# A change to a kernel

A Trainium2 kernel in raw Bass. Each change is traced through the code before it is run; then its result is given, and at the end why.

## The inputs

From the reference program:

~~~python
D_MODEL = 1024
BATCH = 1
SEQ = 256
DEPTH = 1
DEC_BATCH = 8
DEC_SEQ = 1
PAST_LEN = 2048
PAGE_SIZE = 128
MLA_HEADS = 8
Q_LORA = 256
KV_LORA = 128
QK_NOPE = 128
QK_ROPE = 64
V_HEAD = 128
ROPE_THETA = 10000.0
ATTN_SCALE = (QK_NOPE + QK_ROPE) ** -0.5
Q_BLOCK = 128
GLA_HEADS = 4
GLA_DK = 128
GLA_DV = 256
GLA_RANK = 16
GLA_TAU = 16.0
GLA_CHUNK = 64
N_MEM = 256
MEM_HEADS = 4
MEM_HEAD_DIM = 128
N_EXPERTS = 32
TOP_K = 4
D_FF = 1024
SWIGLU_LIMIT = 7.0
SWIGLU_ALPHA = 1.702
EPS = 1e-6
MLA_V_WIDTH = MLA_HEADS * V_HEAD
GLA_K_WIDTH = GLA_HEADS * GLA_DK
GLA_V_WIDTH = GLA_HEADS * GLA_DV
MEM_WIDTH = MEM_HEADS * MEM_HEAD_DIM
IN_SPLITS = (Q_LORA, KV_LORA, QK_ROPE, GLA_K_WIDTH, GLA_K_WIDTH, GLA_V_WIDTH, GLA_V_WIDTH, GLA_RANK, D_MODEL, D_MODEL)
D_IN = Q_LORA + KV_LORA + QK_ROPE + 2 * GLA_K_WIDTH + 2 * GLA_V_WIDTH + GLA_RANK + 2 * D_MODEL
kernel_name = "hybrid_mla_gla_moe_decode_step"
~~~

The reference program's inputs, by name, type and shape:

~~~text
x_prompt: float32 [1, 256, 1024]
x_sample: float32 [8, 1, 1024]
cache_kv_latent: float32 [1, 160, 128, 128]
cache_k_rope: float32 [1, 160, 128, 64]
state_gla: float32 [1, 8, 4, 128, 256]
cache_mem_k: float32 [1, 8, 256, 4, 128]
cache_mem_v: float32 [1, 8, 256, 4, 128]
page_table: int32 [8, 16]
mem_prompt: float32 [1, 256, 1024]
g_attn: float32 [1, 1024]
w_in: float32 [1, 1024, 5584]
g_q: float32 [1, 256]
g_kv: float32 [1, 128]
w_uq: float32 [1, 256, 1536]
w_uk: float32 [1, 128, 8, 128]
w_uv: float32 [1, 128, 8, 128]
w_a2: float32 [1, 16, 512]
b_a: float32 [1, 512]
g_gla: float32 [1, 256]
w_o_mla: float32 [1, 1024, 1024]
w_o_gla: float32 [1, 1024, 1024]
w_out: float32 [1, 1024, 1024]
g_mem: float32 [1, 1024]
w_mk: float32 [1, 1024, 512]
w_mv: float32 [1, 1024, 512]
g_cross: float32 [1, 1024]
w_mq: float32 [1, 1024, 512]
w_mo: float32 [1, 512, 1024]
g_ffn: float32 [1, 1024]
w_router: float32 [1, 1024, 32]
b_router: float32 [1, 32]
w_gate_up: float32 [1, 32, 1024, 2048]
b_gate_up: float32 [1, 32, 2048]
w_down: float32 [1, 32, 1024, 1024]
b_down: float32 [1, 32, 1024]
g_final: float32 [1024]
~~~

## The kernel

This version passes the check below. Parts that the changes do not touch are left out, as marked.

~~~python
from contextlib import ExitStack
import numpy as np
import concourse.bass as bass
from concourse import mybir
ALU = mybir.AluOpType
ACT = mybir.ActivationFunctionType
F32 = mybir.dt.float32
I32 = mybir.dt.int32
U32 = mybir.dt.uint32
AX = mybir.AxisListType.X
P = 128
D = 1024
KC = D // P
PROMPT, SAMPLE = 256, 8
T = PROMPT + SAMPLE
TILES = [(0, 128), (128, 128), (256, 8)]
H_MLA, NOPE, ROPE, LORA = 8, 128, 64, 128
H_GLA, DK, DV, CH = 4, 128, 256, 64
NCH = PROMPT // CH
H_MEM, NMEM = 4, 256
NE, TOPK, DFF = 32, 4, 1024
CAP = 64
SEATS = CAP - SAMPLE
MAX_PASS = -(-PROMPT // SEATS)
# ... lines 25 to 34 left out
GAINS = {"g_attn": 0, "g_mem": 8, "g_cross": 16, "g_ffn": 24, "g_final": 32, "g_q": 40, "g_kv": 42, "g_gla": 43, "b_a": 45}
# ... lines 36 to 41 left out
N_CONST = sum(n for _, n in CONSTS.values())
KEPT = CONSTS["before"][0] + CONSTS["before"][1]
A_NORMED, A_TABLE = 19840, 19840 + KC * T
A_SMALL = A_TABLE + N_CONST - KEPT
MOE_END = 13352
ARENA = MOE_END + 3 * SLOT
assert A_SMALL + 896 + 1024 <= ARENA
def constants():
# ... lines 50 to 78 left out
    pick = np.zeros((8, 8, 32), f)
    for b in range(8):
        pick[b, b] = 1
    put("pick", pick.reshape(8, 256))
# ... lines 83 to 89 stand in the diff
       + ["ga"] + EARLY[0:2] + [f"la{h}" for h in range(4)]
       + [n for h in range(8) for n in EARLY[2 + 2 * h:4 + 2 * h] + AT_UNIT.get(h, []) + [f"att{h}"]]
# ... lines 92 to 101 left out
TURN = (["gains0", "gains1", "uk0", "uk1"] + [f"m{c}" for c in range(8)]
# ... lines 103 to 107 left out
TI = {n: i for i, n in enumerate(TURN)}
# ... lines 109 to 120 left out
def build(nc, ins, outs, consts, gains):
# ... lines 122 to 126 left out
    with ctx:
        sems = {}
        def S(name):
            if name not in sems:
                sems[name] = ctx.enter_context(nc.semaphore("s_" + name))
            return sems[name]
        def sb(name, n, dt=F32, p=P):
            return ctx.enter_context(nc.sbuf_tensor(name, [p, n], dt))
        B = [ctx.enter_context(nc.psum_tensor(f"bank{i}", [P, 512], F32)) for i in range(8)]
# ... lines 136 to 142 left out
        A = sb("arena", ARENA)
        normed = A[:, A_NORMED:A_NORMED + KC * T]
        table = A[:, A_TABLE:A_TABLE + N_CONST - KEPT]
        whole = sb("npass", 4, I32)
# ... lines 147 to 149 left out
        ident, ones = con("ident"), con("ones")
        def slot(n):
            if n < RING_SLOTS:
                return ring[:, n * SLOT:(n + 1) * SLOT]
            o = {6: MOE_END, 7: 0, 8: MOE_END + SLOT, 9: MOE_END + 2 * SLOT}[n]
            return A[:, o:o + SLOT]
        def view(o, n, b=None):
            v = A[:, o:o + n]
            return v if b is None else v.rearrange("p (a b) -> p a b", b=b)
        X = ring[:, 4 * SLOT:6 * SLOT]
# ... lines 160 to 162 left out
        h_T = resid[:].rearrange("p (c t) -> p c t", t=T)
        n_T = normed.rearrange("p (c t) -> p c t", t=T)
# ... lines 165 to 170 stand in the diff
            v = view(o[0], n, b)
            o[0] += n
# ... lines 173 to 188 left out
        own_lat, own_rope = (view(18480 + 256 * i, 256).rearrange("p (b k) -> p b k", k=32) for i in range(2))
# ... lines 190 to 206 left out
        def turned(eng, name):
            eng.wait_ge(turn_sem(name), TI[name] // 2 + 1)
        def lin_done(eng, name):
            eng.wait_ge(S("product_out"), LI[name] + 1)
# ... lines 211 to 217 left out
        def w_ready(eng, name):
            n = RI[name]
            eng.wait_ge(S(f"slot{RING_SLOT[n]}_loaded"), 16 * (len(before_in_slot(n)) + 1))
        x_tok = xview(0, 3072, D)
# ... lines 222 to 225 left out
        X_BANK = [B[i] for i in (0, 1, 2, 3, 7, 4, 5, 6)]
        row_sums = view(14806, 5)
        square_junk = [view(a, 1024) for a in (8384, 9408, 16432, 17456, 11520)]
        lat = [xview(1024 * i, 1024, 128) for i in range(4)]
# ... lines 230 to 236 left out
        gqT, gkT = view(15408, 1056, T), view(15408 + 1056, 1056, T)
        gla, gb = view(2048, 1056, T), view(2048 + 1056, 1056, T)
        gvT = big5
        q_pairs, q_turned = view(6272, 4 * T, T), view(11552, 4 * T, T)
        ge, gtmp = view(17520, 1056, T), xview(4096, 1056, T)
        states = view(2048, 4096).rearrange("p (h c v) -> p h c v", h=H_GLA, c=NCH)
        q_wide = view(18816, 1024).rearrange("p (h b k) -> p h b k", h=H_GLA, k=32)
        o_smp = xview(5152, 256)
        st_buf = [view(2048 + 1024 * i, 1024, DV) for i in range(4)]
# ... lines 246 to 259 stand in the diff
                return [(v_tok[:, c, 512 * g:512 * g + 512], P, (0, 512))]
            return [(vs_tok[32 * g:32 * g + SAMPLE, :], SAMPLE, (0, 512))]
        o_tok = view(12608, 2048, D)
# ... lines 263 to 275 left out
        xshift, xsum, xinv = (view(2560 + 16 * i, 10) for i in range(3))
# ... lines 277 to 289 left out
        wselT = moe_buf(T)
# ... lines 291 to 297 left out
        y_rows = moe_buf(1024)
# ... lines 299 to 312 left out
        def hn_part(i):
            tt, g = ROWS[i]
            n = TILES[tt][1]
            src = row_bank(i)[0:n, :].rearrange("t (p k) -> t k p", k=KC)
# ... lines 317 to 320 left out
        def _(sp):
# ... lines 322 to 328 left out
            for half in range(2):
                for name, w, at in (("gv", w_in, C_GV), ("gg", w_in, C_GG), ("zm", w_in, C_ZM), ("zg", w_in, C_ZG),
                                    ("om", w_o_mla, 0), ("og", w_o_gla, 0), ("wo", w_out, 0)):
# ... lines 332 to 343 stand in the diff
                sp.dma_start(into(RING_SLOT[n], nk, cols), src).then_inc(S(f"slot{RING_SLOT[n]}_loaded"), 16)
                if name == "in_a":
                    sp.dma_start(m_tok, mem_prompt[0].rearrange("(t p) d -> p t d", p=P)).then_inc(S("mem_loaded"), 16)
                    sp.dma_start(table, consts[:, KEPT:]).then_inc(S("const_loaded"), 16)
                    sp.dma_start(wuk, w_uk[0].rearrange("r h n -> r (h n)")).then_inc(S("uk_loaded"), 16)
            def load_expert(n, rows, used=None):
                if used is not None:
                    sp.wait_ge(S(f"slot{n}_used"), used)
                sp.dma_start(slot(n).rearrange("p (c n) -> p c n", n=rows.shape[-1]), rows).then_inc(S(f"slot{n}_loaded"), 16)
            def gate_up_of(e, j):
                if isinstance(e, int):
                    return w_gate_up[0, e].rearrange("(p c) n -> p c n", p=P)[:, 2 * j:2 * j + 2, :]
                return w_gate_up[0, bass.ds(e, 1)].rearrange("o (p c) n -> p (o c) n", p=P)[:, 2 * j:2 * j + 2, :]
# ... lines 357 to 366 left out
            def loads_of_pass(p):
# ... lines 368 to 390 left out
                for i, n in enumerate(LAST_DOWN_SLOT):
                    sp.wait_ge(S(f"slot{n}_used"), p * (NE // 2 + 1) + NE // 2)
                    sp.dma_start(slot(n)[:, 0:2 * D].rearrange("p (c n) -> p c n", n=D), down_of(NE - 1, i // 2)[:, 2 * (i % 2):2 * (i % 2) + 2, :])\
                        .then_inc(S(f"slot{n}_loaded"), 16)
# ... lines 395 to 397 left out
            lin_full(sp, last_reader[1])
            load_expert(1, gate_up_of(0, 1))
            lin_full(sp, last_reader[2])
            load_expert(2, gate_up_of(0, 2))
            lin_full(sp, "xs")
            load_expert(6, gate_up_of(0, 3))
# ... lines 404 to 414 stand in the diff
                load_expert(DOWN_SLOT[h], down_of(0, h))
            loads_of_pass(0)
            sp.wait_ge(S("npass"), 1)
            npass = sp.value_load(whole[0:1, 0:1], min_val=1, max_val=MAX_PASS)
            with sp.If(npass > 1):
# ... lines 420 to 424 left out
            sp.wait_ge(S(f"slot{DOWN_SLOT[0]}_used"), npass * N_DOWN)
            r = GAINS["g_final"]
            sp.dma_start(g_rows, gains[r:r + KC, :].rearrange("(o c) p -> o (c p)", o=1).to_broadcast([P, D])).then_inc(S("g_rows"), 16)
            for tt, (t0, n) in enumerate(TILES):
                dst = y_prompt[0, t0:t0 + n, :] if tt < 2 else y_sample[:, 0, :]
                sp.wait_ge(S("y_rows_out"), tt + 1)
                if tt == 2:
                    sp.wait_ge(S("rstd"), 10)
                sp.dma_start(dst, y_tok[0:n, tt, :]).then_inc(S("y_stored"), 16)
            sp.wait_ge(S("y_stored"), 48)
        @block.gpsimd
        def _(pool):
            pool.dma_start(pages[0:16, 0:8].bitcast(I32), page_table.rearrange("b j -> j b"), allow_slow_non_contiguous=True)\
                .then_inc(S("pages_loaded"), 16)
            pool.wait_ge(S("x_loaded"), 48)
# ... lines 440 to 442 left out
            pool.dma_start(b_r[:], b_router.to_broadcast([P, NE])).then_inc(S("small_loaded"), 16)
# ... lines 444 to 450 stand in the diff
                off = bass.IndirectOffsetOnAxis(ap=idx[:, n // 4 % 2, 4 * (n // 8) + j:4 * (n // 8) + j + 1], axis=0)
                pool.indirect_dma_start(lat[j].rearrange("p a b -> p (a b)"), None, lat_rows, off).then_inc(S(f"lat{j}"), 16)
# ... lines 453 to 455 left out
            pool.wait_ge(S("turn_full"), TI["m7"] + 1)
            for n in range(16):
# ... lines 458 to 460 left out
                if n == 7:
                    turned(pool, "ckvt")
                    turned(pool, "krt")
                    for tt, (t0, m) in enumerate(TILES):
                        dl = o_lat_p[0, 0, t0:t0 + m, :] if tt < 2 else o_lat_s[0, :, 0, :]
                        dr = o_rope_p[0, 0, t0:t0 + m, :] if tt < 2 else o_rope_s[0, :, 0, :]
                        pool.dma_start(dl, ckv_tok[0:m, tt, :]).then_inc(S("stored"), 16)
                        pool.dma_start(dr, kr_tok[0:m, tt, :]).then_inc(S("stored"), 16)
            for n in range(16):
# ... lines 470 to 474 left out
                if n == 3:
                    for tt in range(2):
                        turned(pool, f"mkt{tt}")
                        pool.dma_start(o_memk_p[0, 0, tt * P:(tt + 1) * P].rearrange("p h d -> p (h d)"), mk_tok[tt]).then_inc(S("mem_k_stored"), 16)
# ... lines 479 to 493 stand in the diff
            pool.dma_start(o_state_p[0, 0].rearrange("h k v -> k h v"), states[:, :, NCH - 1, :]).then_inc(S("state_p_out"), 16)
# ... lines 495 to 498 left out
            pool.wait_ge(S("turn_full"), TI["xk7_0"] + 1)
# ... lines 500 to 502 left out
            pool.wait_ge(S("y_rows"), 4)
            pool.dma_start(y_rows[0:32, :], b_down[0]).then_inc(S("b_down"), 16)
            for j in range(4):
                pool.dma_start(b_gu[32 * j:32 * j + 32, :], b_gate_up[0, :, 512 * j:512 * j + 512]).then_inc(S("b_gate_up"), 16)
            pool.wait_ge(S("stored"), 16 * 7)
# ... lines 508 to 510 left out
        def _(pe):
# ... lines 512 to 522 left out
            def turn(name, parts):
                assert TURN[order[1]] == name, name
                order[1] += 1
                i = TI[name]
                if i >= 2:
                    pe.wait_ge(turn_sem(name), i // 2)
                for at, src in parts:
                    k, m = src.shape[0], src.shape[-1]
                    r = src.base_partition()
                    mm = nc.tensor.transpose(turn_bank(name)[0:m, at:at + k], src, ident[r:r + k, r:r + k])
                mm.then_inc(S("turn_full"), 1)
            def norm(k, src, nchunk, width, groups=1):
                pe.wait_ge(S("squares"), squares_before(k) + 1)
                for g in range(groups):
                    for c in range(nchunk):
                        mm = nc.tensor.matmul(B[4 + g][:, 0:width], ones, src[:, (g * nchunk + c) * width:(g * nchunk + c + 1) * width],
                                              start=(c == 0), stop=(c == nchunk - 1))
                mm.then_inc(S("square_sums"), 1)
            def norm_chunk(k, c, width=T):
                pe.wait_ge(S("squares"), squares_before(k) + c + 1)
                mm = nc.tensor.matmul(B[4][:, 0:width], ones, squares[:, c * width:(c + 1) * width], start=(c == 0), stop=(c == KC - 1))
                if c == KC - 1:
                    mm.then_inc(S("square_sums"), 1)
            def w(name, nk, cols):
                return slot(RING_SLOT[RI[name]])[:, 0:nk * cols].rearrange("p (c n) -> p c n", c=nk)
            def project(names, ring_name, nk, cols, rhs, width=T, m=P, first=0):
                w_ready(pe, ring_name)
                for j, name in enumerate(names):
                    a = first + m * j
                    open_bank(name)
                    for k in range(nk):
# ... lines 554 to 563 stand in the diff
                    turned(pe, f"gains{c - 6}")
                for tt, (t0, n) in enumerate(TILES):
                    mm = nc.tensor.transpose(X_BANK[c][:, t0:t0 + n], x_tok[0:n, tt, c * P:(c + 1) * P], ident[0:n, 0:n])
# ... lines 567 to 585 left out
            mm.then_inc(S("square_sums"), 1)
# ... lines 587 to 648 left out
            def past_scores(g):
                pe.wait_ge(S("keys_turned"), 8 * g + 8)
                for c in range(6):
                    for j in range(4):
                        for a in range(4):
                            rows = slice(32 * a, 32 * a + 32)
# ... lines 655 to 687 left out
            for h in range(H_GLA):
                lin(f"la{h}", [(w_a2_sb[:, 128 * h:128 * h + 128], ga)], T)
            def turn_at_unit(u):
                if u in (1, 2):
# ... lines 692 to 707 stand in the diff
            def pair_scores(k):
                if k == 0:
# ... lines 710 to 716 left out
                for qb, cols in QUERY_BLOCKS:
                    for odd in range(2):
                        half = slice(ROPE * odd, ROPE * odd + ROPE)
# ... lines 720 to 733 left out
            def past_values(i):
# ... lines 735 to 737 left out
                for j in range(4):
                    pe.wait_ge(S(f"lat{j}"), 16 * (5 + i))
# ... lines 740 to 749 left out
            for u in range(8):
# ... lines 751 to 763 left out
                        values_up(int(name[2]))
# ... lines 765 to 784 stand in the diff
                mm.then_inc(S("state_read"), 1)
            def chunk_scores(tt):
                pe.wait_ge(S("gla_qk"), 1)
                open_bank(f"A{tt}")
                for h in range(H_GLA):
                    for odd in range(2):
                        t0 = P * tt + CH * odd
                        mm = nc.tensor.matmul(lin_bank(f"A{tt}")[CH * odd:CH * odd + CH, CH * h:CH * h + CH], gkT[:, h, t0:t0 + CH],
                                              gqT[:, h, t0:t0 + CH], start=True, stop=True)
# ... lines 794 to 806 stand in the diff
                turn(f"ko{tt}", [(128 * h, gtmp[:, h, P * tt:P * tt + P]) for h in range(H_GLA)])
            turned(pe, "ko0")
            turned(pe, "ko1")
            for h in range(H_GLA):
# ... lines 811 to 814 left out
                for tt in range(2):
                    for odd in range(2):
                        rows = slice(CH * odd, CH * odd + CH)
# ... lines 818 to 830 left out
            for tt in range(2):
                for pair in range(2):
                    name = f"go{2 * tt + pair}"
                    open_bank(name)
                    for h in (2 * pair, 2 * pair + 1):
                        at = DV * (h % 2)
                        for odd in range(2):
                            rows = slice(CH * odd, CH * odd + CH)
                            mm = nc.tensor.matmul(lin_bank(name)[rows, at:at + DV], AT[rows, tt, h, :], v_tok[rows, tt, DV * h:DV * h + DV],
                                                  start=True, stop=(tt + odd == 0))
                        for odd in range(2):
                            c = 2 * tt + odd
                            rows = slice(CH * odd, CH * odd + CH)
# ... lines 844 to 868 left out
            for h in range(4):
                open_bank(f"mq{h}")
                for k in range(KC):
                    if h == 0:
                        pe.wait_ge(S("gained"), k + 1)
                    mm = nc.tensor.matmul(lin_bank(f"mq{h}")[:, 0:T], w("mq", 8, 512)[:, k, P * h:P * h + P], n_T[:, k, :],
# ... lines 875 to 881 stand in the diff
                for qb in range(2):
# ... lines 883 to 950 left out
            def turn_row_tile(i):
                tt, g = ROWS[i]
                t0, n = TILES[tt]
# ... lines 954 to 958 left out
            def keep_clock(n):
                for _ in range(n):
                    nc.tensor.transpose(B[3][:, 0:P], ident, ident)
# ... lines 962 to 964 left out
                mm = nc.tensor.matmul(lin_bank("lg")[NE * (k % 4):NE * (k % 4) + NE, 0:T], w_r[:, NE * k:NE * k + NE], n_T[:, k, :], start=(k < 4), stop=(k >= 4))
# ... lines 966 to 972 stand in the diff
            for tt, (t0, n) in enumerate(TILES):
                lin(f"lt{tt}", [(rstd2[:, 0, t0:t0 + n], eyes[:, 0:NE])], NE, n)
            turned(pe, "xp2")
            turned(pe, "xp3")
# ... lines 977 to 982 left out
            nc.tensor.matmul(ranks[:, 0:2 * NE], con("before"), take_wide[:, NE:3 * NE], start=False, stop=False)
            nc.tensor.matmul(ranks[:, 2 * NE:3 * NE], ones, take[:, 0, :], start=False, stop=True).then_inc(S("product_full"), 1)
# ... lines 985 to 1126 left out
            def rows_of_residual(tt):
                t0, n = TILES[tt]
# ... lines 1129 to 1132 left out
            def add_to_rows(done):
                for tt, (t0, n) in enumerate(TILES):
                    for g in range(2):
                        mm = nc.tensor.matmul(Y_BANK[tt][g][0:n, :], wselT[:, t0:t0 + n], y_rows[:, 512 * g:512 * g + 512], start=False, stop=True)
                        if done:
                            mm.then_inc(S(done), 1)
            def experts(p):
                expert_pair(0, p, True)
                with pe.Fori(1, NE // 2 - 1) as q:
                    expert_pair(q, p, False)
# ... lines 1143 to 1148 stand in the diff
                    pe.wait_ge(S("weights_copied"), p * (NE // 2) + 1)
                    add_to_rows(None)
                    pe.wait_ge(S("selected"), p * (NE // 2) + 1)
                    pe.wait_ge(S("x_pair"), p * NE)
# ... lines 1153 to 1161 stand in the diff
            order = [0]
            steps = [0]
            def link(ins):
                steps[0] += 1
                ins.then_inc(S("act_step"), 1)
                act.wait_ge(S("act_step"), steps[0])
            def out(name, dst, func=ACT.Copy, m=P, width=T, src=None, **kw):
# ... lines 1169 to 1171 left out
                nc.scalar.activation(dst, lin_bank(name)[0:m, 0:width] if src is None else src, func, **kw).then_inc(S("product_out"), 1)
            def gain(c, n, name):
                act.wait_ge(S("resid_added"), KC * n + c + 1)
                nc.scalar.activation(n_T[:, c, :], h_T[:, c, :], ACT.Copy, scale=gT[:, GAINS[name] + c:GAINS[name] + c + 1]).then_inc(S("gained"), 1)
            def turn_out(name, parts):
                assert TI[name] % 2 == 1, name
                act.wait_ge(S("turn_full"), TI[name] + 1)
                for dst, m, (a, b) in parts:
                    ins = nc.scalar.copy(dst, turn_bank(name)[0:m, a:b])
                ins.then_inc(S("turned_by_act"), 1)
# ... lines 1182 to 1187 stand in the diff
                act.wait_ge(S("x_turned"), c + 1)
                nc.scalar.activation(n_T[:, c, :], X_BANK[c][:, 0:T], ACT.Copy, scale=gT[:, GAINS["g_attn"] + c:GAINS["g_attn"] + c + 1])\
                    .then_inc(S("x_gained"), 1)
            def square_rows(i, src, n):
                nc.scalar.activation(square_junk[i][0:n, :], src, ACT.Square, scale=float(D ** -0.5), accum_out=row_sums[0:n, i:i + 1])\
# ... lines 1193 to 1198 left out
            act.wait_ge(S("x_loaded"), 48)
# ... lines 1200 to 1207 left out
            for c in range(1, KC, 2):
                act.wait_ge(S("turn_full"), TI[f"m{c}"] + 1)
# ... lines 1210 to 1299 left out
            for h in range(8):
# ... lines 1301 to 1310 left out
                for name in AT_UNIT.get(h, []):
# ... lines 1312 to 1318 left out
                    else:
                        out(name, big2[:, :, PROMPT + 4 * i:PROMPT + 4 * i + 4],
# ... lines 1321 to 1328 stand in the diff
                out(f"A{tt}", AT[:, tt].rearrange("p h t -> p (h t)"), width=256)
            for tt in range(2):
                if TI[f"ko{tt}"] % 2:
                    turn_out(f"ko{tt}", [(ko_tok[:, tt, :], P, (0, 512))])
            act.wait_ge(S("gla_inverse"), 1)
            link(nc.scalar.activation(gla_scale[:, 8:9], gla_scale[:, 8:9], ACT.Sqrt))
            nc.scalar.activation(o_smp, SCORE_BANK[:, 0:DV], ACT.Copy, scale=gla_scale[:, 8:9]).then_inc(S("o_sample"), 1)
# ... lines 1336 to 1344 left out
            out("spick", gla_out.rearrange("p (h j) t -> p j h t", j=2)[:, :, :, PROMPT:T],
                src=lin_bank("spick")[:, 0:64].rearrange("p (j h b) -> p j h b", j=2, h=H_GLA))
# ... lines 1347 to 1356 left out
            for c in range(KC):
                out(f"zm{c}", sig_zm[:, c, :], ACT.Sigmoid)
                if c == 3:
                    for h in range(H_GLA):
                        if TI[f"gt{h}"] % 2:
                            act.wait_ge(S("turn_full"), TI[f"gt{h}"] + 1)
                            for j in range(2):
                                ins = nc.scalar.activation(gla_out[:, 2 * h + j, 0:PROMPT], turn_bank(f"gt{h}")[:, DV * j:DV * j + DV], ACT.Copy,
                                                           scale=gT[:, GAINS["g_gla"] + j:GAINS["g_gla"] + j + 1])
# ... lines 1366 to 1408 left out
            for g in range(2):
                out(f"xpv{g}", xov[g], width=512, scale=xinv[:, 8:9])
            probs_out(2)
            probs_out(3)
            memory_out(2)
            out("xpick", xo[:, :, PROMPT:T], src=lin_bank("xpick")[:, 0:32].rearrange("p (b h) -> p h b", b=8))
            memory_out(3)
            nc.scalar.activation(xsum[:, 9:10], xinv[:, 8:9], ACT.Sqrt)
            def row_tile_out(i):
                act.wait_ge(S("rows_turned"), i + 1)
                dst, src = hn_part(i)
                tt = ROWS[i][0]
                nc.scalar.activation(dst, src, ACT.Copy, scale=rstd_tok[0:TILES[tt][1], tt:tt + 1]).then_inc(S("rows_copied"), 1)
# ... lines 1422 to 1428 left out
            nc.scalar.activation(rstd_tok[0:SAMPLE, 2:3], rstd_tok[0:SAMPLE, 2:3], ACT.Sqrt).then_inc(S("rstd"), 1)
# ... lines 1430 to 1432 left out
            order[0] += 4
# ... lines 1434 to 1441 stand in the diff
                    nc.scalar.copy(xg[:, 4 * half:4 * half + 4, :].rearrange("p k (e c) -> p k e c", e=2)[:, :, :, 0:SEATS],
                                   B[2 + 3 * half][:].rearrange("p (k e c) -> p k e c", k=4, e=2)[:, :, :, 0:SEATS]).then_inc(S("x_pair"), 1)
                    if half == 0 and isinstance(g, int) and g == 0:
# ... lines 1445 to 1449 left out
            def hidden_out(n):
                act.wait_ge(S("hidden_turned"), n + 1)
                nc.scalar.copy(hT.rearrange("p a b -> p (a b)"), B[3][:]).then_inc(S("hT"), 1)
            def sigmoid(n):
                act.wait_ge(S("gate"), n + 1)
                nc.scalar.activation(sg, gate, ACT.Sigmoid, scale=1.702).then_inc(S("sigmoid"), 1)
            def down_out(p, e, odd):
                if isinstance(e, int) and e >= N_DOWN:
                    act.wait_ge(S(f"slot{LAST_DOWN_SLOT[-1]}_used"), (p + 1) * (NE // 2 + 1))
                else:
                    act.wait_ge(S(f"slot{DOWN_SLOT[1]}_used"), p * N_DOWN + e + 1)
                for half in range(1 if isinstance(e, int) and e == NE - 1 else 2):
                    nc.scalar.copy(y_rows[CAP * odd:CAP * odd + CAP, 512 * half:512 * half + 512], B[4][CAP * half:CAP * half + CAP, :])\
                        .then_inc(S("y_rows"), 1)
            def expert_pair(q, p, first, last=False):
# ... lines 1465 to 1476 left out
                nc.scalar.copy(wselT, B[6][:, 0:T]).then_inc(S("weights_copied"), 1)
                if last:
                    sigmoid(n + 1)
# ... lines 1480 to 1485 stand in the diff
                expert_pair(NE // 2 - 1, p, False, True)
# ... lines 1487 to 1489 left out
            act.wait_ge(S("npass"), 1)
            npass = act.value_load(whole[0:1, 0:1], min_val=1, max_val=MAX_PASS)
# ... lines 1492 to 1495 left out
            def squares_of_rows(tt, g):
                i, n = 2 * tt + g, TILES[tt][1]
                act.wait_ge(S("sum_rows"), i + 1)
                nc.scalar.activation(y_junk[0:n, i, :], Y_BANK[tt][g][0:n, :], ACT.Square, scale=float(D ** -0.5),
                                     accum_out=y_mean[0:n, i:i + 1]).then_inc(S("sum_squared"), 1)
            def root_of_rows(tt):
                n = TILES[tt][1]
                act.wait_ge(S("inverse"), 7 + tt)
                nc.scalar.activation(y_mean[0:n, 6 + tt:7 + tt], y_mean[0:n, 6 + tt:7 + tt], ACT.Sqrt).then_inc(S("rstd"), 1)
# ... lines 1505 to 1517 left out
        def _(dve):
            V = nc.vector
            steps = [0]
            def link(ins):
                steps[0] += 1
                ins.then_inc(S("dve_step"), 1)
                dve.wait_ge(S("dve_step"), steps[0])
            def turn_out(name, parts):
                assert TI[name] % 2 == 0, name
                dve.wait_ge(S("turn_full"), TI[name] + 1)
                for dst, m, (a, b) in parts:
                    ins = V.tensor_copy(dst, turn_bank(name)[0:m, a:b])
                ins.then_inc(S("turned_by_dve"), 1)
            def square(src, dst):
                V.tensor_tensor(dst, src, src, ALU.mult).then_inc(S("squares"), 1)
            def square_chunk(src, c, width):
                V.tensor_tensor(squares[:, c * width:(c + 1) * width], src, src, ALU.mult).then_inc(S("squares"), 1)
# ... lines 1535 to 1631 left out
            for odd in range(2):
                half = slice(64 * odd, 64 * odd + 64)
# ... lines 1634 to 1705 left out
            def recurrence_step(u):
# ... lines 1707 to 1709 left out
                if u in (4, 5):
                    for h in (2 * u - 8, 2 * u - 7):
                        V.tensor_tensor_scan(gb[:, h, 0:PROMPT], con("carry"), gla[:, h, 0:PROMPT], 0.0, ALU.mult, ALU.add).then_inc(S("cumulated"), 1)
# ... lines 1713 to 1718 left out
                if u == 9:
                    lin_done(dve, "gq3")
                    dve.wait_ge(S("decays"), 1)
                    V.tensor_tensor(gqT[:, :, pr], gqT[:, :, pr], ge[:, :, pr], ALU.mult)
                if u == 10:
                    lin_done(dve, "gk3")
                    dve.wait_ge(S("k_factors"), 1)
# ... lines 1726 to 1738 stand in the diff
            def rows_of_unit(u):
                for name in TURN_AT_UNIT.get(u, []):
                    if TI[name] % 2 == 0:
                        turn_out(name, row_parts(name))
# ... lines 1743 to 1757 left out
                recurrence_step(2 * h + 1)
            for b in range(8):
# ... lines 1760 to 1770 stand in the diff
            AT3 = AT.rearrange("p c h t -> p (c h) t")
            link(V.tensor_scalar(AT3, AT3, 3.0e38, -3.0e38, ALU.min, ALU.max))
            V.tensor_tensor(AT3, AT3, bc(con("upto")[:, None, :], [P, 8, CH]), ALU.mult).then_inc(S("gla_scores"), 1)
            for tt in range(2):
                if TI[f"ko{tt}"] % 2 == 0:
# ... lines 1776 to 1798 left out
            for h in range(H_GLA):
                if TI[f"gt{h}"] % 2 == 0:
                    dve.wait_ge(S("turn_full"), TI[f"gt{h}"] + 1)
# ... lines 1802 to 1806 left out
                else:
                    turned(dve, f"gt{h}")
                    V.tensor_tensor(gla_out[:, 2 * h:2 * h + 2, 0:PROMPT], gla_out[:, 2 * h:2 * h + 2, 0:PROMPT],
                                    silu_gg[:, 2 * h:2 * h + 2, 0:PROMPT], ALU.mult).then_inc(S("gla_gated"), 1)
            lin_done(dve, "om7")
            link(V.tensor_tensor(mla_out, mla_out, sig_zm, ALU.mult))
            for c in range(KC):
                lin_done(dve, f"og{c}")
                link(V.tensor_tensor(big2[:, c, :], big2[:, c, :], sig_zg[:, c, :], ALU.mult))
                V.tensor_tensor(mla_out[:, c, :], mla_out[:, c, :], big2[:, c, :], ALU.add).then_inc(S("merged"), 1)
            residuals = [0]
            def add_to_residual(parts_of, between=None):
                for c in range(KC):
# ... lines 1820 to 1826 stand in the diff
                        if c < KC - 1:
                            link(ins)
                        else:
                            ins.then_inc(S("squares"), 1)
                    if between is not None:
                        between(c)
            def evacuated(name, src):
                def part(c):
# ... lines 1835 to 1950 left out
            V.tensor_copy(whole[0:1, 0:1], cnts[0:1, 31 + MAX_PASS:32 + MAX_PASS]).then_inc(S("npass"), 1)
# ... lines 1952 to 1990 left out
                V.tensor_copy(y_rows[CAP:2 * CAP, 512:1024], B[4][CAP:2 * CAP, :]).then_inc(S("y_rows"), 1)
            experts(0)
            dve.wait_ge(S("npass"), 1)
            npass = dve.value_load(whole[0:1, 0:1], min_val=1, max_val=MAX_PASS)
# ... lines 1995 to 2029 left out
def kernel(**inputs):
# ... lines 2031 to 2033 left out
    arrays, ins = {}, []
# ... lines 2035 to 2038 left out
    rows = np.concatenate([np.ascontiguousarray(inputs[name]).reshape(-1, P) for name in GAINS])
    arrays["in_gains"] = rows
    gains = nc.dram_tensor("in_gains", rows.shape, F32, kind="ExternalInput").ap()
    table = constants()
# ... lines 2043 to 2048 left out
~~~

## The check

Each version is built for the chip and then run in the instruction-level simulator with its race detector on. The run must end, and the outputs must be finite and agree with the reference within bounds. A version can fail by a data race, a semaphore race, a deadlock, NaN or inf, wrong values, a read of memory that it has not written, or a refusal by the build. The simulator fills memory that was never written with NaN and refuses most reads of bytes that still belong to an earlier tile. The race detector takes semaphore waits and drains, with what follows from them, as order. Queue order serves between TensorE's matmuls and transposes, except in the row-tile case below; on another engine it does not order a compute instruction's write after an earlier compute instruction's read, whatever the distance. It also counts as data races, when nothing orders them, two engines on one PSUM bank and 32-partition quadrant, reads included; two matmuls from different row tiles of one tiling mode into one bank and quadrant; and two Pool instructions in which different Q7 cores both read or both write the same 16 partitions, the cores being counted from each operand's start partition. A wait on an engine's compute instruction covers its earlier compute instructions. Most reads of SBUF or PSUM bytes last written under another tensor's name are refused, padding included.

## Change 1, to the kernel above

~~~diff
--- before.py
+++ after.py
@@ -83,7 +83,7 @@
     return c
 EARLY = [f"gv{c}" for c in range(4)] + [f"gq{h}" for h in range(4)] + [f"gk{h}" for h in range(4)] + [f"gv{c}" for c in range(4, 8)]
 AT_UNIT = {1: ["pv0"], 2: ["pv1"], 3: ["ol0", "pv2"], 5: ["pv3"], 6: ["ol1"], 7: [f"uv{h}" for h in range(7)]}
-TURN_AT_UNIT = {1: ["P1_0", "P1_1"], 2: ["P1_2", "P1_3"], 5: ["ks"], 7: [f"v{n}" for n in range(6)]}
+TURN_AT_UNIT = {1: ["P1_0", "P1_1"], 2: ["P1_2", "P1_3"], 7: [f"v{n}" for n in (4, 5, 0, 1, 2, 3)]}
 LIN = (["cq0", "cq1", "ckv", "kr", "rotk", "mk0"]
        + [f"qn{h}" for h in range(8)] + [f"qr{j}" for j in range(4)] + [f"rot{j}" for j in range(4)]
        + [f"ql{h}" for h in range(8)] + ["mk1", "qb", "own0", "own1", "rep0", "rep1", "mk2", "mk3", "mv0", "mv1"]
@@ -165,6 +165,7 @@
         memk = view(0, 1024, NMEM)
         memv = view(1024, 1024, 512)
         squares = view(2048, 2112)
+        row_squares = [view(A_TABLE + T * i, T) for i in range(2)]
         big2, big3, big4, big5 = (view(4160 + 2112 * i, 2112, T) for i in range(4))
         o = [12608]
         def small(n, b=None):
@@ -246,14 +247,13 @@
         v_tok = xview(0, 2048, D)
         ko_tok = xview(2048, 1024, 512)
         AT = xview(3072, 512).rearrange("p (c h t) -> p c h t", c=2, h=H_GLA)
-        vs_tok, ks_tok, row_mask = view(A_SMALL + 256, 512), A[0:64, 14816:15072], view(15072, 32)
-        k_rows = slot(3)[0:64, 0:2048].rearrange("p (b n) -> p b n", b=SAMPLE)
+        vs_tok = view(A_SMALL + 256, 512)
+        v_wide = [slot(3)[:, 1024 * i:1024 * i + 1024] for i in range(4)]
+        v_rows = nc.dram_tensor("v_rows", (SAMPLE, H_GLA * DV), F32, kind="Internal").ap()
         def row_parts(name):
             if name[0] == "P":
                 c = int(name[3])
                 return [(past[:, 1, 512 * c:512 * c + 512], P, (0, 512))]
-            if name == "ks":
-                return [(ks_tok[32 * g:32 * g + SAMPLE, :], SAMPLE, (256 * g, 256 * g + 256)) for g in range(2)]
             n = int(name[1])
             c, g = n // 2, n % 2
             if n < 4:
@@ -332,12 +332,10 @@
                     trunk[f"{name}{half}"] = (w_cols(w, at + 512 * half, 512), 8, 512)
             sp.dma_start(C[:], consts[:, 0:KEPT]).then_inc(S("units_loaded"), 16)
             sp.dma_start(gain_rows[0:N_GAINS, :], gains).then_inc(S("gains_loaded"), 16)
-            for tt, (t0, n) in enumerate(TILES):
-                src = x_prompt[0, t0:t0 + n, :] if tt < 2 else x_sample[:, 0, :]
-                sp.dma_start(x_tok[0:n, tt, :], src).then_inc(S("x_loaded"), 16)
+            sp.dma_start(x_tok[:, 0, :], x_prompt[0, 0:P, :]).then_inc(S("x_loaded"), 16)
             for n, (name, _) in enumerate(RING):
                 if name == "zm0":
-                    sp.wait_ge(S("kv_sample"), 8)
+                    sp.wait_ge(S("kv_sample"), 16)
                 elif before_in_slot(n):
                     lin_full(sp, RING[before_in_slot(n)[-1]][1])
                 src, nk, cols = trunk[name]
@@ -404,11 +402,11 @@
             lin_full(sp, "xpv1")
             load_expert(4, gate_up_of(1, 0))
             load_expert(5, gate_up_of(1, 1))
+            lin_done(sp, "xh3")
+            sp.wait_ge(S("stored"), 16 * 7)
+            load_expert(7, gate_up_of(1, 3))
             lin_full(sp, last_reader[0])
             load_expert(0, gate_up_of(1, 2))
-            sp.wait_ge(S("square_sums"), 5)
-            sp.wait_ge(S("stored"), 16 * 7)
-            load_expert(7, gate_up_of(1, 3))
             lin_full(sp, "lg")
             sp.wait_ge(S("rows_turned"), 6)
             for h in range(2):
@@ -444,7 +442,7 @@
             lat_rows = cache_lat[0].rearrange("n (g t) r -> (n g) (t r)", g=16)
             rope_rows = cache_rope[0].rearrange("n (g t) r -> (n g) (t r)", g=16)
             def store_state(b):
-                pool.wait_ge(S("state_new"), b + 1)
+                pool.wait_ge(S("state_half"), 2 * b + 2)
                 pool.dma_start(o_state_s[0, b].rearrange("h k v -> k h v"), st_buf[b % 4]).then_inc(S(f"state_out{b % 4}"), 16)
             def gather_past(n, with_rope):
                 j = n % 4
@@ -479,15 +477,30 @@
                     lin_done(pool, "mv1")
                     pool.dma_start(o_memv_p[0, 0].rearrange("(t p) h d -> p t (h d)", p=P), memv).then_inc(S("stored"), 16)
             pool.wait_ge(S("gla_qk"), 1)
+            def widen_values(b):
+                if b >= 4:
+                    pool.wait_ge(S("kv_sample"), 2 * (b - 3))
+                pool.dma_start(v_wide[b % 4], v_rows[b:b + 1, :].to_broadcast([P, H_GLA * DV])).then_inc(S(f"lat{b % 4}"), 16)
             for b in range(8):
                 if b == 2:
+                    turned(pool, "v4")
+                    turned(pool, "v5")
+                    for g in range(2):
+                        pool.dma_start(v_rows[:, 512 * g:512 * g + 512], vs_tok[32 * g:32 * g + SAMPLE, :]).then_inc(S("v_rows"), 16)
+                    pool.wait_ge(S("v_rows"), 32)
+                    widen_values(0)
+                    widen_values(1)
                     lin_full(pool, "uv7")
                 if b >= 4:
+                    widen_values(b)
+                    store_state(b - 3)
                     pool.wait_ge(S(f"state_out{b % 4}"), 16)
                     pool.wait_ge(S("state_read"), b - 3)
                 pool.dma_start(st_buf[b % 4], state_gla[0, b].rearrange("h k v -> k h v")).then_inc(S(f"state_in{b % 4}"), 16)
-                if b >= 3:
-                    store_state(b - 3)
+                if b in (2, 3):
+                    widen_values(b)
+                if b == 3:
+                    store_state(0)
             for b in range(5, 8):
                 store_state(b)
             pool.wait_ge(S("states_done"), 1)
@@ -554,10 +567,17 @@
                         mm = nc.tensor.matmul(lin_bank(name)[0:m, 0:width], w(ring_name, nk, cols)[:, k, a:a + m], rhs[:, k, 0:width],
                                               start=(k == 0), stop=(k == nk - 1))
                     mm.then_inc(S("product_full"), 1)
+            def zero_products(n):
+                zeros = own_lat.rearrange("p b k -> p (b k)")
+                for _ in range(n):
+                    nc.tensor.matmul(X_BANK[3][:, 0:P], zeros[:, 0:P], zeros[:, P:2 * P], start=True, stop=True)
+            pe.wait_ge(S("dve_step"), 1)
+            zero_products(5)
             pe.wait_ge(S("units_loaded"), 16)
             pe.wait_ge(S("gains_loaded"), 16)
             turn("gains0", [(0, gain_rows[0:32, :])])
             turn("gains1", [(0, gain_rows[32:N_GAINS, :])])
+            zero_products(5)
             pe.wait_ge(S("x_loaded"), 48)
             for c in range(KC):
                 if c >= 6:
@@ -692,16 +712,13 @@
                     pe.wait_ge(S("past_exp"), 2)
                     for c in (2 * u - 2, 2 * u - 1):
                         turn(f"P1_{c}", [(128 * t, past[:, 1, 512 * c + 128 * t:512 * c + 128 * t + 128]) for t in range(4)])
-                if u == 5:
-                    lin_done(pe, "gk3")
-                    turn("ks", [(128 * h, gkT[:, h, PROMPT:T]) for h in range(H_GLA)])
                 if u == 7:
                     lin_done(pe, "gv7")
+                    for g in range(2):
+                        turn(f"v{4 + g}", [(128 * j, gvT[:, 4 * g + j, PROMPT:T]) for j in range(4)])
                     for tt in range(2):
                         for g in range(2):
                             turn(f"v{2 * tt + g}", [(128 * j, gvT[:, 4 * g + j, P * tt:P * tt + P]) for j in range(4)])
-                    for g in range(2):
-                        turn(f"v{4 + g}", [(128 * j, gvT[:, 4 * g + j, PROMPT:T]) for j in range(4)])
             def values_up(h):
                 w_ready(pe, "uv")
                 lin(f"uv{h}", [(w("uv", 1, 1024)[:, 0, 128 * h:128 * h + 128], big2[:, h, :])], T)
@@ -765,20 +782,10 @@
                 unit_values(u)
             lin_done(pe, "att7")
             values_up(7)
-            turned(pe, "ks")
-            turned(pe, "v4")
-            turned(pe, "v5")
-            def outer_products(b):
-                if b:
-                    pe.wait_ge(S("state_new"), b)
-                pe.wait_ge(S("k_rows"), b + 1)
-                for h in (0, 2, 1, 3):
-                    rows, i = slice(32 * (h // 2), 32 * (h // 2) + SAMPLE), h % 2
-                    mm = nc.tensor.matmul(B[5 + h // 2][:, DV * i:DV * i + DV], k_rows[rows, b, 128 * i:128 * i + 128],
-                                          vs_tok[rows, DV * i:DV * i + DV], start=True, stop=True)
-                mm.then_inc(S("kv_sample"), 1)
+            turned(pe, "v2")
+            turned(pe, "v3")
             def state_times_q(b):
-                pe.wait_ge(S("state_new"), b + 1)
+                pe.wait_ge(S("state_half"), 2 * b + 2)
                 for h in range(H_GLA):
                     mm = nc.tensor.matmul(SCORE_BANK[32 * h:32 * h + 32, 0:DV], q_wide[:, h, b, :], st_buf[b % 4][:, h, :],
                                           start=(b == 0), stop=(b == 7))
@@ -794,13 +801,13 @@
                 mm.then_inc(S("product_full"), 1)
             pe.wait_ge(S("q_wide"), 1)
             for b in range(8):
-                outer_products(b)
                 if b < 6:
                     project([f"gg{b}"], f"gg{b // 4}", 8, 512, n_T, first=128 * (b % 4))
                 else:
                     chunk_scores(b - 6)
-                if b >= 1:
-                    state_times_q(b - 1)
+                if b >= 2:
+                    state_times_q(b - 2)
+            state_times_q(6)
             state_times_q(7)
             pe.wait_ge(S("gla_kout"), 1)
             for tt in range(2):
@@ -875,7 +882,7 @@
                                           start=(k == 0), stop=(k == KC - 1))
                 mm.then_inc(S("product_full"), 1)
                 if h == 0:
-                    norm(5, squares, 1, T)
+                    norm(5, row_squares[0], 1, T)
             def memory_scores(h):
                 if h >= 2:
                     pe.wait_ge(S("x_exped"), h - 1)
@@ -966,7 +973,7 @@
             mm.then_inc(S("product_full"), 1)
             pe.wait_ge(S("squares"), squares_before(6) + 1)
             for tt, (t0, n) in enumerate(TILES):
-                mm = nc.tensor.matmul(B[4][0:n, tt:tt + 1], squares[:, t0:t0 + n], ones[:, 0:1], start=True, stop=True)
+                mm = nc.tensor.matmul(B[4][0:n, tt:tt + 1], row_squares[0][:, t0:t0 + n], ones[:, 0:1], start=True, stop=True)
             mm.then_inc(S("square_sums"), 1)
             lin_done(pe, LIN[LI["lt0"] - 4])
             lin_done(pe, "lg")
@@ -1143,6 +1150,10 @@
                 expert_pair(NE // 2 - 1, p, False, True)
             experts(0)
             npass = pe.value_load(whole[0:1, 0:1], min_val=1, max_val=MAX_PASS)
+            with pe.If(npass < 2):
+                pe.wait_ge(S("y_rows"), 2 * NE + 4)
+                pe.wait_ge(S("weights_copied"), NE // 2 + 1)
+                add_to_rows("sum_rows")
             with pe.If(npass > 1):
                 with pe.Fori(1, npass) as p:
                     pe.wait_ge(S("y_rows"), p * (2 * NE) + 4)
@@ -1153,9 +1164,9 @@
                     gather(0)
                     gather(1)
                     experts(p)
-            pe.wait_ge(S("y_rows"), npass * (2 * NE) + 4)
-            pe.wait_ge(S("weights_copied"), npass * (NE // 2) + 1)
-            add_to_rows("sum_rows")
+                pe.wait_ge(S("y_rows"), npass * (2 * NE) + 4)
+                pe.wait_ge(S("weights_copied"), npass * (NE // 2) + 1)
+                add_to_rows("sum_rows")
             assert order == [len(LIN), len(TURN)]
         @block.scalar
         def _(act):
@@ -1182,6 +1193,8 @@
             def root(k, dst):
                 act.wait_ge(S("inverse"), k)
                 nc.scalar.activation(dst, dst, ACT.Sqrt).then_inc(S("rstd"), 1)
+            act.dma_start(x_tok[:, 1, :], x_prompt[0, P:PROMPT, :]).then_inc(S("x_loaded"), 16)
+            act.dma_start(x_tok[0:SAMPLE, 2, :], x_sample[:, 0, :]).then_inc(S("x_loaded"), 16)
             turn_out("gains1", [(gT[:, 32:N_GAINS], P, (0, N_GAINS - 32))])
             turned(act, "gains0")
             for c in range(KC):
@@ -1321,8 +1334,23 @@
                             src=lin_bank(name)[:, 0:32].rearrange("p (j h) -> p h j", j=4))
                 out(f"att{h}", big2[:, h, 0:PROMPT], width=PROMPT)
             out("uv7", big3[:, 7, :])
+            def outer_products(b):
+                act.wait_ge(S(f"lat{b % 4}"), 16 * (8 + b // 4 + 1))
+                if b == 0:
+                    turned(act, "v2")
+                    turned(act, "v3")
+                for half in range(2):
+                    if b:
+                        act.wait_ge(S("state_half"), 2 * b - 1 + half)
+                    for h in (2 * half, 2 * half + 1):
+                        ins = nc.scalar.activation(B[5 + half][:, DV * (h % 2):DV * (h % 2) + DV], v_wide[b % 4][:, DV * h:DV * h + DV], ACT.Copy,
+                                                   scale=gkT[:, h, PROMPT + b:PROMPT + b + 1])
+                    ins.then_inc(S("kv_sample"), 1)
             for b in range(6):
                 out(f"gg{b}", silu_gg[:, b, :], ACT.Silu)
+                outer_products(b)
+            outer_products(6)
+            outer_products(7)
             act.wait_ge(S("state_read"), 8)
             nc.scalar.activation(gla_junk[:, 0:DV], SCORE_BANK[:, 0:DV], ACT.Square, accum_out=gla_sum[:, 8:9]).then_inc(S("o_sample_squared"), 1)
             for tt in range(2):
@@ -1434,8 +1462,6 @@
             act.wait_ge(S("top_shifted"), 1)
             nc.scalar.activation(weights, weights, ACT.Exp).then_inc(S("top_exp"), 1)
             order[0] += 1
-            if TI["cwt"] % 2:
-                turn_out("cwt", [(wselT[0:NE, :], NE, (0, T))])
             def gathered(g):
                 for half in range(2):
                     act.wait_ge(S("gathered"), 2 * g + half + 1)
@@ -1480,6 +1506,8 @@
                 down_out(p, 2 * q, 0)
             def experts(p):
                 gathered(p * (NE // 2))
+                if isinstance(p, int) and TI["cwt"] % 2:
+                    turn_out("cwt", [(wselT[0:NE, :], NE, (0, T))])
                 expert_pair(0, p, True)
                 with act.Fori(1, NE // 2 - 1) as q:
                     expert_pair(q, p, False)
@@ -1726,13 +1754,6 @@
                     V.tensor_tensor(gtmp[:, :, pr], gtmp[:, :, pr], gkT[:, :, pr], ALU.mult).then_inc(S("gla_kout"), 1)
                 if u == 11:
                     V.tensor_tensor(gkT[:, :, pr], gkT[:, :, pr], gb[:, :, pr], ALU.mult).then_inc(S("gla_qk"), 1)
-                if u == 10:
-                    V.memset(ks_tok, 0.0)
-                    link(V.tensor_reduce(row_mask, ident.rearrange("p (j e) -> p e j", j=4), AX, ALU.add))
-                if u in (12, 13):
-                    turned(dve, "ks")
-                    for b in range(4 * u - 48, 4 * u - 44):
-                        V.tensor_scalar(k_rows[:, b, :], ks_tok, row_mask[0:64, b:b + 1], None, ALU.mult).then_inc(S("k_rows"), 1)
                 if u == 15:
                     link(V.memset(q_wide, 0.0))
                     V.tensor_copy(q_wide.rearrange("p h b k -> p h (b k)")[:, :, 0:256:33], gqT[:, :, PROMPT:T]).then_inc(S("q_wide"), 1)
@@ -1760,11 +1781,12 @@
                 st = st_buf[b % 4]
                 t = PROMPT + b
                 dve.wait_ge(S(f"state_in{b % 4}"), 16 * (b // 4 + 1))
-                dve.wait_ge(S("kv_sample"), b + 1)
-                for h in range(4):
-                    ins = V.scalar_tensor_tensor(out=st[:, h, :], in0=st[:, h, :], scalar=ge[:, h, t:t + 1],
-                                                 in1=B[5 + h // 2][:, DV * (h % 2):DV * (h % 2) + DV], op0=ALU.mult, op1=ALU.add)
-                ins.then_inc(S("state_new"), 1)
+                for half in range(2):
+                    dve.wait_ge(S("kv_sample"), 2 * b + half + 1)
+                    for h in (2 * half, 2 * half + 1):
+                        ins = V.scalar_tensor_tensor(out=st[:, h, :], in0=st[:, h, :], scalar=ge[:, h, t:t + 1],
+                                                     in1=B[5 + half][:, DV * (h % 2):DV * (h % 2) + DV], op0=ALU.mult, op1=ALU.add)
+                    ins.then_inc(S("state_half"), 1)
             dve.wait_ge(S("o_sample_squared"), 1)
             inverse_of_mean(slice(8, 9))
             lin_done(dve, "A1")
@@ -1820,7 +1842,7 @@
                     residuals[0] += 1
                     V.tensor_tensor(h_T[:, c, :], h_T[:, c, :], parts_of(c), ALU.add).then_inc(S("resid_added"), 1)
                     dve.wait_ge(S("resid_added"), residuals[0])
-                    total, part = squares[:, 0:T], squares[:, T:2 * T]
+                    total, part = row_squares
                     link(V.tensor_tensor(part if c else total, h_T[:, c, :], h_T[:, c, :], ALU.mult))
                     if c:
                         ins = V.tensor_tensor(total, total, part, ALU.add)
~~~

### Trace

1. Hunks in order:
- `TURN_AT_UNIT` and turn order: `ks` goes, v4 and v5 come first.
- `row_squares`: two 264-column views at `A_TABLE`.
- `v_wide` in slot 3, DRAM `v_rows`; `k_rows`, `ks_tok`, `row_mask` go.
- SP: x loads split with ACT; `zm0` waits `kv_sample` 16; the slot 7 load moves up, with `lin_done(sp, "xh3")` in place of `square_sums` 5.
- Pool: `widen_values`, `lat{j}` reused, `store_state` on `state_half`.
- PE: `zero_products` into B[3]; outer products removed; `state_times_q` shifted; norms 5 and 6 read `row_squares`; final `add_to_rows` split over two Ifs.
- ACT: outer products into B[5] and B[6]; `cwt` copy moved.
- DVE: state update by halves; residual squares in `row_squares`.

2. x loads. One SP DMA and two ACT DMAs each add 16 to `x_loaded`, total 48. The printed waits on PE, Pool and ACT are for 48, so only the full sum passes. Both ACT DMAs are fp32 plain copies, legal on HWDGE.

3. `zero_products`. The stationary and moving operands are columns 18480..18735. `square_junk` ends at 17456+1024=18480, so it does not touch them. The wait is `dve_step` 1; the first DVE link is left out, so who fills these bytes is undecided here. The output is B[3], columns 0:128. The gains turns are guarded at c=6 and c=7, whose X banks are B[5] and B[6], so B[3] is not a turn bank. The later transposes of c=3 follow on the PE queue.

4. Values widened. Pool waits for v4 and v5, writes `v_rows` twice, waits 32, then reads it back broadcast: DRAM write and read are ordered. Slot 3 must hold 4*1024=4096 columns. SLOT is at least 4096, since a gate_up piece is 2 chunks of 2048. v4 follows `lin_done(pe, "gv7")` on PE, which puts the earlier PE readers behind it.

5. `lat` counts. Two loops of 16 gathers give 8 per j, or 128; `past_values` reaches 16*(5+3)=128, which agrees. Widening b=0 makes 144 and ACT waits 16*(8+0+1)=144. b=4 makes 160 and waits `kv_sample` 2*(4-3)=2 first, which follows ACT's wait for 144. b=7 waits 8, after outer product 3. No two transfers of one `lat` wait can be confused.

6. Outer products and banks. For b=0 ACT waits for v2 and v3, the last turns in the two turn banks, then writes fp32 to B[5] and B[6]; an SBUF scale operand and a 4-byte PSUM write are legal. For b=1, half 0 waits `state_half` 1 and half 1 waits 2. DVE reads bank 5+half after `kv_sample` 2b+half+1, so b=1 takes 3 and 4. For b=7 ACT waits 14 and 15 and DVE 15 and 16. Each bank alternates strictly. `gkT` at column 256+b comes through a `product_out` wait behind the v turns, while DVE's late `gkT` writes touch only `pr`, the prompt part.

7. Could Pool deadlock? At b=3 it issues load 3, widens 3, and stores 0 after `state_half` 2, which needs only widening 0 and state load 0. At b=4 it widens 4 after `kv_sample` 2, stores 1 after `state_half` 4, and waits `state_read` 1. PE gives that in trip 2, after gg2; gg2 needs no Pool event beyond those already issued. At b=7 `state_read` 4 comes from `state_times_q(3)` in trip 5. The cycle does not close. `state_times_q(7)` waits 16, so the ko turns reach B[5] and B[6] after the last DVE read.

8. `row_squares`. A_TABLE is 19840+2112=21952, so both views lie in 21952..22480, the first constants after `before`. Their names are left out. Slot 9, if SLOT is 4096, covers 21544..25640, so a later weight load does overlap the views; its printed gate is `lin_full(sp, "lg")` plus `rows_turned` 6, and the place of `rows_turned` against norm 6 is not printed. No conclusion from this place.

9. Slot 7. `slot(7)` has o=0 and `load_expert` writes all of it: 2 chunks of 2048, columns 0..4095. Tenants in it include `memk`, `memv` (0..2047), old `squares` (2048..4159), and `xshift, xsum, xinv = (view(2560 + 16 * i, 10) ...)`: 2560, 2576, 2592. Moving the residual squares away removes only `squares` as a late user. Question: is every use of `xsum` and `xinv` before the wait now placed in front of the load?

10. The ACT tail reads:
`out("xpick", ...)`, `memory_out(3)`, then `nc.scalar.activation(xsum[:, 9:10], xinv[:, 8:9], ACT.Sqrt)`. The last reads column 2600 and writes column 2585, on all partitions, and increments nothing. `lin_done(sp, "xh3")` waits `product_out` for LI["xh3"]+1; by its name that is the output of the last memory head, `memory_out(3)`, whose body is left out. The wait covers ACT compute instructions up to that one. The Sqrt stands behind it.

11. Could another wait cover the Sqrt? `lin_full(sp, "xpv1")` is a PE event belonging to earlier products. `stored` 112 counts Pool's output stores, none gated by this Sqrt in the printed lines. Loads 4 and 5 carry only earlier conditions. `lin_full(sp, last_reader[0])` now stands behind the slot 7 load. The old `square_sums` 5, which tied the load to the late norm and so to later work, is gone. Nothing printed orders the DMA's write of columns 2585 and 2600 against ACT's write and read there. The value is a throwaway table preload, so results need not change, yet the detector counts a write against a read and two writes without order.

12. Remaining places. The PE Ifs are exclusive: npass 1 runs the first `add_to_rows("sum_rows")` with `y_rows` 68 and `weights_copied` 17, equal to the old formula at npass=1; the other path keeps the old waits. The `cwt` copy to `wselT` moves after the first `gathered`, and only for integer p, so once.

13. Weighing. The bank handover and the widened values close by counts. The early slot 7 load overlaps the trailing ACT Sqrt on `xsum` and `xinv` on every schedule as far as ordering goes. The open points, `dve_step` 1 and the table's first columns, rest on unseen lines. The forecast is a data race on columns 2585 and 2600.

Verdict before the run: it fails with a data race (chance of passing: 22 in 100).

### Result

The version failed with a data race.

~~~text
RaceCondition: Single-core race (core 0)
WRITE(arena) without proper synchronization with prior op READ(arena) which is Activation instruction #301, but this WRITE is only synchronized with Activation instructions through #300. The current op is SDMA packets on HWDGE queue of SP (qSPDynamicHW) engines 0,1,2,3,4,5,6,7,8,9,10,11,12,13,14,15 (#35 on engine 0).
Prior Instruction I-5128 : ACT Activation out=[dt.float32@arena_set+2585:[[25640, 128], [1, 1]]] in=[dt.float32@arena_set+2600:[[25640, 128], [1, 1]], 0, 1, 0] func=ActivationFunctionType.Sqrt 
Current Instruction I-113 :  SP DMACopy wait:S[s_stored]>=112 out=[dt.float32@arena_set:[[25640, 128], [1, 4096]]] in=[dt.float32@in_w_gate_up_set+2109440:[[16384, 128], [1, 4096]]] queue=qSPDynamicHW mode=Copy oob_is_err=True cce_op=AluOpType.bypass single_packet=False ant_dge_precooked=True  update:S[s_slot7_loaded]+=16
~~~

## Trying a fix

Step 11 of the trace already found this: I-113's 4096-column write is the slot 7 load, ordered through Activation #300, while Sqrt I-5128 is #301, reading column 2600 and writing 2585. SP needs the Sqrt's own completion; `o_sample_squared`, raised once before by ACT, can carry it as 2.

~~~diff
--- before.py
+++ after.py
@@ -404,4 +404,5 @@
             load_expert(5, gate_up_of(1, 1))
             lin_done(sp, "xh3")
+            sp.wait_ge(S("o_sample_squared"), 2)
             sp.wait_ge(S("stored"), 16 * 7)
             load_expert(7, gate_up_of(1, 3))
@@ -1442,5 +1443,5 @@
             out("xpick", xo[:, :, PROMPT:T], src=lin_bank("xpick")[:, 0:32].rearrange("p (b h) -> p h b", b=8))
             memory_out(3)
-            nc.scalar.activation(xsum[:, 9:10], xinv[:, 8:9], ACT.Sqrt)
+            nc.scalar.activation(xsum[:, 9:10], xinv[:, 8:9], ACT.Sqrt).then_inc(S("o_sample_squared"), 1)
             def row_tile_out(i):
                 act.wait_ge(S("rows_turned"), i + 1)
~~~

Only the Sqrt can raise `o_sample_squared` from 1 to 2, so SP's load follows its read of 2600 and its write of 2585. DVE waits for 1, and the second increment comes later on ACT, after the increment that wait counted. No semaphore is added, and the early load keeps its place. The risks are a left-out use of this semaphore and a hidden race around `row_squares`. Chance of passing: 80 in 100.

The patched version passed the check.

The patched version passed; it was not run on a chip. The patch cures the fault: the slot 7 load now waits for the Sqrt itself. It gives up only the overlap of that load, and of SP's later loads, with the Sqrt. "Only the Sqrt can raise `o_sample_squared` from 1 to 2" and "raised once before by ACT" hold for the printed lines; for the left-out ones they are guesses that the pass bears out. The early placement was not tested apart from the other hunks.

## Why change 1 failed

Before change 1 the load stood behind `lin_full(sp, last_reader[0])` and `square_sums` 5. Likely these come after later ACT work and so covered the Sqrt; the linking lines are left out.

The deciding rule, from the check, is that a DMA write into reused bytes must be ordered after each earlier compute access to them, by semaphore waits or drains and what follows from them; a wait on an ACT compute instruction covers that instruction and ACT's earlier compute instructions, not the next. The Trainium skill (the architecture page) also calls unsynchronized concurrent access to the same memory a real hazard. On a chip, a Sqrt write landing after the DMA would overwrite one loaded weight column on all partitions. Not run.

The trace in hindsight. The forecast was right, and step 10 decided it with step 11. Step 6 is false in "For b=7 ACT waits 14 and 15": 2b-1+half gives 13 and 14; DVE's 15 and 16 stand. Step 11 is misleading in "so results need not change": the discarded Sqrt result could land on a loaded weight. Steps 3, 6, 8 and 10 leaned on left-out lines. The patched version's pass settles, for the simulator, the `dve_step` 1 and slot 9 doubts, along with the Pool ordering.

To carry over. When a load into reused memory is moved earlier and its gate changed, list every access to each small view inside the overwritten range. Include dummy activations that signal nothing, and check that the new wait, or other order that remains, covers each one.
